# A change to a kernel

A Trainium2 kernel in raw Bass. Each change is traced through the code before it is run; then its result is given, and at the end why.

## The inputs

From the reference program:

~~~python
D_MODEL = 1024
BATCH = 1
SEQ = 512
DEPTH = 1
GRID_W = 64
D_MIX = D_MODEL
EPS = 1e-6
CONV_W = 256
CONV_K = 3
NA_HEADS = 4
NA_DH = 64
NA_W = NA_HEADS * NA_DH
NA_KH = 8
NA_KW = 16
GDN_HEADS = 4
GDN_DK = 128
GDN_DV = 128
GDN_W = GDN_HEADS * GDN_DV
GDN_CONV_K = 3
GDN_CHUNK = 64
GDN_QKV = 2 * GDN_HEADS * GDN_DK + GDN_W
IN_SPLITS = (CONV_W, CONV_W, CONV_W, NA_W, NA_W, NA_W, GDN_QKV, GDN_W, 2 * GDN_HEADS, 2 * GDN_HEADS)
D_IN = 3 * CONV_W + 3 * NA_W + GDN_QKV + GDN_W + 4 * GDN_HEADS
N_GROUPS = 4
EXPERTS_PER_GROUP = 8
N_EXPERTS = N_GROUPS * EXPERTS_PER_GROUP
TOP_K = 2
D_EXPERT = 512
MOE_BLOCK = 256
CHUNK = 64
GM_BLOCK = 128
GM_GROUP_DIM = 128
GM_WIDTH = D_MODEL
GM_GROUPS = GM_WIDTH // GM_GROUP_DIM
HG_DK = 128
HG_DV = 128
HG_HEADS = D_MODEL // 128
HG_KWIDTH = HG_HEADS * HG_DK
HG_WIDTH = HG_HEADS * HG_DV
HG_CHUNK = 16
D_FF = -((-8 * D_MODEL) // (3 * 256)) * 256
PLE_DIM = 256
ALPHA = (2.0 * DEPTH) ** 0.25
BETA = (8.0 * DEPTH) ** -0.25
def setup_inputs(seed=0):
    out = dict(first_inputs(seed))
    for name, value in second_inputs(seed + 1).items():
        if name != "x":
            out[name + "_2"] = value
    for name, value in third_inputs(seed + 2).items():
        if name != "x":
            out[name + "_3"] = value
    return out
def setup_inputs(seed=0):
    import zlib
    import numpy as np
    out = dict(_drawn_inputs(seed))
    spreads = {}
    factors = {'gdn_norm_w': 2.909,
     'router_group_b': 4.058,
     'router_expert_b': 3.47,
     'post_norm1_3': 8.0,
     'conv_b_3': 2.783,
     'conv_ln_g_3': 2.692,
     'conv_b_out_3': 2.743,
     'lambda_q1_3': 8.0,
     'lambda_k1_3': 6.316,
     'head_norm_3': 3.004,
     'pre_norm2_3': 2.756}
    for name, (base, spread) in spreads.items():
        noise = np.random.default_rng([zlib.crc32(name.encode()), seed]).standard_normal(out[name].shape)
        drawn = base * np.exp(spread * noise) if base else spread * noise
        out[name] = __import__('jax').numpy.asarray(drawn.astype(out[name].dtype))
    for name, factor in factors.items():
        out[name] = (out[name] * factor).astype(out[name].dtype)
    return out
~~~

## The kernel

This version passes the check below. Parts that the changes do not touch are left out, as marked.

~~~python
from contextlib import ExitStack
import concourse.bass as bass
from concourse import mybir
ALU = mybir.AluOpType
ACT = mybir.ActivationFunctionType
AX_X = mybir.AxisListType.X
F32 = mybir.dt.float32
R = mybir.dt.float32r
I32 = mybir.dt.int32
U32 = mybir.dt.uint32
P = 128
T = 512
TT = T // P
# ... lines 14 to 26 left out
N_BLK = N_EXP + N_SPILL + 1
N_PAIR = N_BLK // 2
# ... lines 29 to 191 left out
def build(nc, w, out):
    L, order = plan(w)
    ctx = ExitStack()
    with ctx:
        sems = {}
        def sem(name):
            if name not in sems:
                sems[name] = ctx.enter_context(nc.semaphore(name))
            return sems[name]
# ... lines 201 to 229 left out
        A = overlaid("A", [P, 48, T], [48 - PARTS_FROM], PARTS_FROM)
# ... lines 231 to 235 left out
        bank = [ctx.enter_context(nc.psum_tensor(f"bank{i}", [P, 512], F32)) for i in range(8)]
# ... lines 237 to 341 left out
        def split_high(act, s, high, rhs=None, rhs_high=None):
# ... lines 343 to 346 left out
            if rhs is not None:
                act.activation(parts(rhs_high(s.q % 2)), rhs, ACT.Copy)
            act.activation(parts(s.shaped(high(s.q % 2))), s.raw(), ACT.Copy).then_inc(sem("split_high"), 1)
# ... lines 350 to 432 left out
        def high_of(act, dst, src):
            return act.activation(parts(dst), src, ACT.Copy)
# ... lines 435 to 538 left out
        W = lambda i: A[:, i, :]
# ... lines 540 to 615 left out
        def sum_apart_act(act, g):
            act.wait_ge(sem("sums_ready"), g.release[1])
            j = 4 * (g.c0 // 512)
            act.activation(mod_raw[:, j:j + 4], bank[7][:, 0:4], ACT.Copy).then_inc(sem("sums_read"), 1)
        def ada_act(act, g, first=False):
            b = read_tile(act, g.first_tile, first)
            j = 4 * (g.c0 // 512)
            act.activation(mod_raw[:, j:j + 4], b[:, 0:4], ACT.Copy).then_inc(sem("tile_read"), 1)
# ... lines 624 to 719 left out
        def in_act(act):
# ... lines 721 to 728 left out
            for j, tile in enumerate(gdn_tiles):
                split(j + 4)
                if j == 9:
                    act.wait_ge(sem(f"ring_loaded{ab_in.slot}"), 16 * ab_in.load)
                    act.activation(parts(ab_high), ring_tile(ab_in), ACT.Copy).then_inc(sem("ab_high"), 1)
                b = read_tile(act, tile, j == 0)
                act.activation(W(12 + j), b[:], ACT.Copy).then_inc(sem("tile_read"), 1)
# ... lines 736 to 741 left out
            act.activation(ab_rows, b[0:16, :], ACT.Copy).then_inc(sem("tile_read"), 1)
            b = read_tile(act, kv.first_tile)
            act.activation(W(8), b[:], ACT.Copy).then_inc(sem("tile_read"), 1)
            sum_apart_act(act, L["ada6"][0])
            act.wait_ge(sem("ab_turned"), 1)
            act.activation(small[:, 16:80], bank[6][:, 0:64], ACT.Copy).then_inc(sem("ab_here"), 1)
            gdn_softplus_act(act)
            b = read_tile(act, kv.first_tile + 1)
            act.activation(W(9), b[:], ACT.Copy).then_inc(sem("tile_read"), 1)
            split(XQ_AT, XQ_AT + 1)
            for t in range(TT):
                b = read_tile(act, kv.first_tile + 2 + t)
                act.activation(nv[:, t, :], b[:, 0:256], ACT.Copy).then_inc(sem("tile_read"), 1)
# ... lines 755 to 757 left out
            for i, (dst, tile) in enumerate(zip((4, 5, 6, 7, 0, 1, 2, 3), tiles_of(*L["xq_in"], *L["cc_in"]))):
# ... lines 759 to 763 left out
                act.activation(W(dst), b[:], ACT.Copy).then_inc(sem("tile_read"), 1)
# ... lines 765 to 891 left out
        def na_act(act):
            def copy_t(v):
                act.wait_ge(*seen("na_turned", v + 1))
                for s in range(2):
                    ins = act.activation(probs2_t(v, s), turn_bank(s)[:], ACT.Copy)
                ins.then_inc(signal("na_probs_t"), 1)
            def evacuate(v):
# ... lines 899 to 902 left out
                act.activation(W(2 + i)[:, q * P:(q + 1) * P], bank[7 * (1 - v % 2)][:, 0:P], ACT.Copy)\
# ... lines 904 to 987 left out
        def gdn_sums_act(act):
            act.wait_ge(*seen("gate_sums", 1))
            act.activation(small[:, 160:192], bank[4][:, 0:32], ACT.Copy).then_inc(signal("gate_exp"), 1)
# ... lines 991 to 1035 left out
        def gdn_turn_act(act):
            act.wait_ge(*seen("l2_done", 2 * GH))
            for a in range(2):
                ins = act.activation(h[:, 4 * a:4 * a + 4, :].rearrange("p a (g n) -> p (a g) n", n=P), spread(sq("ident"), 16), ACT.Copy, scale=0.0)
            ins.then_inc(sem("intra_zeroed"), 1)
            for i in range(2 * TT):
                act.wait_ge(*seen("kv_turned", i + 1))
                if i < TT:
                    act.activation(W(28 + i), bank[6 + i % 2][:], ACT.Copy).then_inc(signal("kv_tokens"), 1)
                else:
                    lo, hi = 2 * (i - TT), 2 * (i - TT) + 1
                    act.activation(v_step(lo)[OWN[0], :], bank[6 + i % 2][OWN[0], :], ACT.Copy)
                    act.activation(v_step(hi)[OWN[1], :], bank[6 + i % 2][OWN[1], :], ACT.Copy)\
# ... lines 1049 to 1166 left out
        def inverse_act(act, b, d, k):
# ... lines 1168 to 1170 left out
            if got:
                act.wait_ge(*seen("inv_pe", inv_pe_at(b, d, k)))
                act.activation(s(got[0]), got[1], ACT.Copy).then_inc(signal("inv_act"), 1)
# ... lines 1174 to 1292 left out
        def scan_act(act):
            for i in range(GN):
                if i == 1:
                    act.wait_ge(*seen("scan_zero", 2))
                for g in range(2):
# ... lines 1298 to 1300 left out
                    for jj in range(2):
                        j = 2 * g + jj
                        ins = act.activation(v_new[:, j * P:(j + 1) * P], bank[g][:, (2 + jj) * P:(3 + jj) * P], ACT.Copy,
# ... lines 1304 to 1309 left out
                for g in range(2):
                    act.wait_ge(*seen("scan_o", 2 * i + g + 1))
                    act.activation(step_out(i)[:, PAIR(g)], bank[2 + g][:, 0:2 * P], ACT.Copy)\
# ... lines 1313 to 1326 left out
                if j:
                    mixed_low(3 + j)
            mixed_low(7)
        def gdn_out_act(act):
            for j in range(GH):
                act.wait_ge(*seen("gdn_sum", j + 1))
                act.activation(W(16 + j), W(12 + j), ACT.Square).then_inc(signal("gdn_squared"), 1)
            act.preload_act_table(ACT.Ln)
            for j in range(GH):
                act.wait_ge(*seen("gdn_summed", j + 1))
                act.activation(W(20 + j), bank[4 + j][:], ACT.Ln, bias=eps, scale=1.0 / GD)\
                    .then_inc(sem("gdn_logged"), 1)
            act.wait_ge(sem("gdn_logged"), GH)
            for j in range(GH):
                act.activation(W(20 + j), W(20 + j), ACT.Exp, scale=-0.5).then_inc(signal("gdn_std"), 1)
            for j in range(GH):
                act.wait_ge(*seen("y_gdn", j + 1))
                high_of(act, mixed_high(4 + j), W(12 + j)).then_inc(sem("mixed_high"), 1)
        def gdn_out_pe(pe):
            pe.wait_ge(*seen("scan_out", 2 * GN))
            for j in range(GH):
                pe.wait_ge(*seen("gdn_squared", j + 1))
                pe.matmul(bank[4 + j][:], sq("ones"), W(16 + j), start=True, stop=True).then_inc(signal("gdn_summed"), 1)
        def out_pe(pe):
            project_split(pe, out_slices, out_high, mixed_high, lambda k: W(MIXED[k]),
                          first=lambda k: pe.wait_ge(sem("mixed_split"), k + 1),
                          behind=lambda k: norm_sum(pe, "n2", k, TMP))
            norm_sum(pe, "n2", KD - 1, TMP)
        def out_act(act):
            for j in range(KD):
                if j + 2 < len(out_slices):
                    split_high(act, out_slices[j + 2], out_high)
                act.wait_ge(sem("tile_read"), L["out"][0].first_tile + j + 1)
                norm_square(act, "n2", j, X(j), TMP)
        def add_gated(dve, gs, gate, n):
            for j, tile in enumerate(tiles_of(*gs)):
                if j + 2 < len(out_slices):
                    split_low(dve, out_slices[j + 2], out_high)
                b = read_tile(dve, tile, j == 0)
                dve.scalar_tensor_tensor(X(j), b[:], gate(j), X(j), ALU.mult, ALU.add)\
                    .then_inc(sem("tile_read"), 1)
        route_w = A[:, 32, 0:288].rearrange("p (k n) -> p k n", k=KD)
        grp8 = A[:, 33, 0:32]
        gmax8 = A[:, 33, 32:64]
        gidx8 = A[:, 33, 64:96].bitcast(U32)
        emax8 = A[:, 33, 96:128]
        eidx8 = A[:, 33, 128:160].bitcast(U32)
        gsel = A[:, 33, 160:176]
        gneg = A[:, 33, 176:192]
        gexp = A[:, 33, 192:208]
        gtop = A[:, 33, 208:212]
        gid = A[:, 33, 212:216]
        eid = A[:, 33, 216:224]
        r1 = A[:, 33, 224:228]
        r2 = A[:, 33, 228:232]
        gates = A[:, 33, 232:240]
        rank = A[:, 33, 240:248]
        over = A[:, 33, 248:256]
        slot_of = A[:, 33, 256:264]
        pos = A[:, 33, 264:272]
        up_to = A[:, 33, 272:280]
        tok_id = A[:, 33, 296:300]
        n_spill = A[:, 33, 304:336]
        spill_end = A[:, 33, 336:368]
        spill_start = A[:, 33, 368:400]
        by_rank = lambda i: A[:, 37, 32 * i:32 * i + 32]
        r_bonus, r_key, r_order, r_light, r_fold, r_extra, r_off, r_over, r_place = (by_rank(i) for i in range(9))
        of_expert = A[:, 37, 288:384]
        step64 = A[:, 37, 384:392]
# ... lines 1396 to 1406 stand in the diff
        last_pair_i = A[0:1, 33, 417:418].bitcast(I32)
        logits = A[:, 34, 0:144]
        el = A[:, 34, 144:272]
        ohs = A[:, 34, 272:400]
        ohs_before = A[:, 32, 288:448]
        table_f = A[:, 34, 400:448]
        table_i = A[0:1, 34, 448:496].bitcast(I32)
        oh = A[:, 35, 0:256]
        prod = A[:, 35, 256:512]
        slot_tok = A[:, 36, 0:N_PAIR].bitcast(U32)
        slot_cur = A[:, 36, 64:66].bitcast(U32)
# ... lines 1418 to 1424 stand in the diff
            for k in range(KD):
                pe.wait_ge(*norm_at("n2", "out", k + 1))
                mm = pe.matmul(bank[5][0:36, :], route_w[:, k, :], Hn(k), start=(k == 0), stop=(k == KD - 1))
            mm.then_inc(sem("logit_rows"), 1)
            for i in range(2 * TT):
                if i == 1:
                    pe.wait_ge(sem("logit_rows_here"), 1)
                    for t in range(TT):
                        mm = pe.transpose(bank[4][:, 36 * t:36 * t + 36], logit_rows[:, t * P:(t + 1) * P],
                                          sq("ident")[0:36, 0:36])
                    mm.then_inc(sem("logits_here"), 1)
                if i >= 2:
                    pe.wait_ge(sem("tok_rows_ready"), i - 1)
                for k in range(4):
                    kk = 4 * (i % 2) + k
                    mm = pe.transpose(bank[6 + i % 2][:, k * P:(k + 1) * P], Hn(kk)[:, (i // 2) * P:(i // 2 + 1) * P],
                                      sq("ident"))
                mm.then_inc(signal("tok_turned"), 1)
            pe.wait_ge(*seen("route_oh", 1))
            pe.matmul(bank[4][:, 0:160], sq("ones"), ohs_before, start=True, stop=False)
            mm = pe.matmul(bank[4][:, 0:128], sq("before"), ohs, start=False, stop=True)
            mm.then_inc(signal("route_cum"), 1)
            pe.wait_ge(sem("route_keys"), 1)
            pe.matmul(bank[5][:, 64:96], sq("ones")[0:32, :], r_above[0:32, :], start=True, stop=True)\
                .then_inc(sem("route_ranked"), 1)
            pe.wait_ge(sem("route_places"), 1)
            pe.matmul(bank[5][:, 96:128], sq("ones")[0:32, :], r_table[0:32, :], start=True, stop=True)\
                .then_inc(sem("route_tabled"), 1)
            keep_busy(pe, 6, 0)
            pe.wait_ge(sem("first_hot"), 1)
            pe.wait_ge(sem("tok_rows_ready"), 2 * TT)
            for k in range(KD):
                for t in range(TT):
                    mm = pe.matmul(bank[2 + k // 4][:, (k % 4) * P:(k % 4 + 1) * P], tok_row(t)[:, k:D:KD],
                                   first_hot(t), start=(t == 0), stop=(t == TT - 1))
                if k % 4 == 3:
                    mm.then_inc(sem("first_rows"), 1)
            pe.wait_ge(*seen("route_place", 1))
            for i in range(2 * TT):
                mm = pe.matmul(bank[5][:, 0:2 * N_PAIR], on_pos(i), on_both(i), start=(i == 0), stop=(i == 2 * TT - 1))
            mm.then_inc(signal("slot_tokens"), 1)
        def tokens_act(act):
            act.wait_ge(*seen("y_gdn", GH))
            rw = A[:, 32, 0:288].rearrange("p (k n) -> p k n", k=KD)
            act.dma_start(rw[:, :, 0:4], w["router_group_w"].rearrange("(k p) n -> p k n", p=P))\
                .then_inc(sem("route_in"), 16)
            act.dma_start(rw[:, :, 4:36], w["router_expert_w"].rearrange("(k p) n -> p k n", p=P))\
                .then_inc(sem("route_in"), 16)
        def tokens_act2(act):
            act.wait_ge(sem("logit_rows"), 1)
            act.activation(logit_rows, bank[5][0:36, :], ACT.Copy).then_inc(sem("logit_rows_here"), 1)
            for i in range(2 * TT):
                if i == 5:
# ... lines 1478 to 1487 stand in the diff
            step = ordered(dve, "route_dve")
            iota = square_iota
            dve.tensor_scalar(step64, iota[:, 0:8], float(CAP), None, ALU.mult)
            dve.tensor_scalar(step128, iota[:, 0:N_PAIR + 1], float(P), None, ALU.mult)
            dve.tensor_scalar(up128, iota, float(P), None, ALU.subtract)
            step(dve.tensor_scalar(r_bonus, iota[:, 0:32], -1.0, None, ALU.mult))
            for i, far in enumerate((1.0, -1.0)):
                dve.memset(r_bonus[:, i:i + 1], far * 2.0 ** 20)
            for t in range(TT):
                step(dve.tensor_scalar(tok_id[:, t:t + 1], part_id[:, 0:1], float(P * t), None, ALU.add))
            dve.wait_ge(sem("logits_here"), 1)
            raw = bank[4][:, 0:144].rearrange("p (t n) -> p t n", t=TT)
            rg, re = row("router_group_b", 4), row("router_expert_b", 32)
            t4 = lambda ap: ap.rearrange("p (t n) -> p t n", t=TT)
            step(dve.tensor_tensor(t4(logits[:, 0:16]), raw[:, :, 0:4], spread(rg, TT), ALU.add))
            step(dve.tensor_tensor(t4(logits[:, 16:144]), raw[:, :, 4:36], spread(re, TT), ALU.add))
            step(dve.memset(grp8, -BIG))
            step(dve.tensor_copy(t4(grp8)[:, :, 0:4], t4(logits[:, 0:16])))
            for t in range(TT):
                s8 = slice(8 * t, 8 * t + 8)
                step(dve.max(gmax8[:, s8], grp8[:, s8]))
                step(dve.max_index(gidx8[:, s8], gmax8[:, s8], grp8[:, s8]))
            step(dve.tensor_copy(gid, t4(gidx8)[:, :, 0]))
            step(dve.tensor_tensor(t4(gsel), spread(iota[:, 0:4], TT), spread(gid, 4, at=2), ALU.is_equal))
            dve.tensor_tensor(t4(gexp), t4(logits[:, 0:16]), spread(t4(gmax8)[:, :, 0], 4, at=2),
                              ALU.subtract).then_inc(signal("route_sub"), 1)
            dve.wait_ge(*seen("route_exp", 1))
            step(dve.tensor_reduce(gtop, t4(gexp), AX_X, ALU.add))
            step(dve.reciprocal(gtop, gtop))
            step(dve.tensor_scalar(gneg, gsel, BIG, BIG, ALU.mult, ALU.subtract))
            g8 = lambda ap: ap.rearrange("p (g n) -> p g n", n=EPG)
            step(dve.tensor_tensor(g8(el), g8(logits[:, 16:144]), spread(gsel, EPG, at=2), ALU.mult))
            step(dve.tensor_tensor(g8(el), g8(el), spread(gneg, EPG, at=2), ALU.add))
            for t in range(TT):
                s8 = slice(8 * t, 8 * t + 8)
                step(dve.max(emax8[:, s8], el[:, 32 * t:32 * t + 32]))
                step(dve.max_index(eidx8[:, s8], emax8[:, s8], el[:, 32 * t:32 * t + 32]))
            step(dve.tensor_copy(eid.rearrange("p (t n) -> p t n", t=TT), t4(eidx8)[:, :, 0:2]))
            dve.tensor_tensor(r1, t4(emax8)[:, :, 1], t4(emax8)[:, :, 0], ALU.subtract).then_inc(signal("route_diff"), 1)
            e32 = lambda ap: ap.rearrange("p (s n) -> p s n", n=32)
            step(dve.tensor_tensor(e32(oh), spread(iota[:, 0:32], 8), spread(eid, 32, at=2), ALU.is_equal))
            ohk = oh.rearrange("p (t k n) -> p t k n", t=TT, k=2)
            step(dve.tensor_tensor(t4(ohs), ohk[:, :, 0, :], ohk[:, :, 1, :], ALU.add))
            ob = lambda t: ohs_before[:, 32 * t:32 * t + 32]
            oc = lambda t: ohs[:, 32 * t:32 * t + 32]
            dve.memset(ob(0), 0.0)
            step(dve.tensor_copy(ob(1), oc(0)))
            for t in range(2, TT):
                step(dve.tensor_tensor(ob(t), ob(t - 1), oc(t - 1), ALU.add))
            dve.tensor_tensor(ob(TT), ob(TT - 1), oc(TT - 1), ALU.add).then_inc(signal("route_oh"), 1)
            dve.wait_ge(*seen("route_exp", 2))
            step(dve.tensor_scalar(r2, r1, 1.0, None, ALU.add))
            step(dve.reciprocal(r2, r2))
            step(dve.tensor_tensor(gates[:, 0:4], r2, gtop, ALU.mult))
            step(dve.tensor_tensor(gates[:, 4:8], gates[:, 0:4], r1, ALU.mult))
            dve.wait_ge(*seen("route_cum", 1))
            pk = prod.rearrange("p (t k n) -> p t k n", t=TT, k=2)
            for k in range(2):
                step(dve.tensor_tensor(pk[:, :, k, :], ohk[:, :, k, :], t4(bank[4][:, 0:128]), ALU.mult))
            step(dve.tensor_reduce(rank, e32(prod), AX_X, ALU.add))
            cnt = bank[4][:, 128:160]
            step(dve.scalar_tensor_tensor(r_key, cnt, 32.0, r_bonus, ALU.mult, ALU.add))
            step(dve.tensor_tensor(r_own, r_key, sq("ident")[:, 0:32], ALU.mult))
            step(dve.tensor_reduce(r_column, r_own, AX_X, ALU.add))
            dve.tensor_scalar(r_above, r_key, r_column, None, ALU.is_lt).then_inc(sem("route_keys"), 1)
            dve.wait_ge(sem("route_ranked"), 1)
            r_order = bank[5][:, 64:96]
            step(dve.tensor_scalar(r_light, r_order, 15.5, None, ALU.is_gt))
            step(dve.tensor_scalar(r_fold, r_order, -1.0, 15.5, ALU.mult, ALU.add))
            step(dve.scalar_tensor_tensor(r_fold, r_order, 15.5, r_fold, ALU.subtract, ALU.max))
            step(dve.scalar_tensor_tensor(r_place, r_fold, -2.0, r_light, ALU.mult, ALU.add))
            step(dve.tensor_scalar(r_place, r_place, float(N_EXP - 1), None, ALU.add))
            step(dve.tensor_tensor(r_own, r_place, sq("ident")[:, 0:32], ALU.mult))
            step(dve.tensor_reduce(r_column, r_own, AX_X, ALU.add))
            dve.tensor_scalar(r_table, iota[:, 0:32], r_column, tok_id[:, 0:1], ALU.is_equal, ALU.mult)\
                .then_inc(sem("route_places"), 1)
            step(dve.tensor_scalar(r_extra, r_fold, 15.0 - N_UNEVEN, CAP / 2.0, ALU.is_gt, ALU.mult))
            step(dve.scalar_tensor_tensor(r_extra, r_fold, 15.0, r_extra, ALU.is_lt, ALU.mult))
            step(dve.scalar_tensor_tensor(r_off, r_extra, float(CAP), r_light, ALU.add, ALU.mult))
            step(dve.scalar_tensor_tensor(r_over, r_light, 2.0 * CAP, r_extra, ALU.mult, ALU.add))
            base, away, above = (of_expert[:, 32 * i:32 * i + 32] for i in range(3))
            step(dve.scalar_tensor_tensor(above, r_off, -2.0, r_over, ALU.mult, ALU.add))
            step(dve.scalar_tensor_tensor(base, r_fold, -float(P), r_off, ALU.mult, ALU.add))
            dve.wait_ge(sem("route_tabled"), 1)
            dve.tensor_copy(table_i[:, 0:32], bank[5][0:1, 96:128]).then_inc(sem("route_table"), 1)
            step(dve.scalar_tensor_tensor(r_over, cnt, float(CAP), above, ALU.subtract, ALU.subtract))
            step(dve.tensor_tensor(prod.rearrange("p (e n) -> p e n", n=8), spread(r_over, 8, at=2), spread(step64, 32),
                                   ALU.is_gt))
            step(dve.tensor_reduce(n_spill, prod.rearrange("p (e n) -> p e n", n=8), AX_X, ALU.add))
            step(dve.tensor_tensor_scan(spill_end, sq("ones")[:, 0:32], n_spill, 0.0, ALU.mult, ALU.add))
            step(dve.tensor_tensor(spill_start, spill_end, n_spill, ALU.subtract))
            step(dve.scalar_tensor_tensor(away, spill_start, float(CAP), above, ALU.mult, ALU.subtract))
            step(dve.tensor_tensor(away, away, base, ALU.subtract))
            each = wide[:, 0:768].rearrange("p (s a n) -> p s a n", s=8, a=3)
            step(dve.tensor_tensor(each, spread(e32(oh), 3, at=2),
                                   spread(of_expert.rearrange("p (a n) -> p a n", a=3), 8), ALU.mult))
            got = of_token.rearrange("p (s a) -> p s a", s=8)
            step(dve.tensor_reduce(got, each, AX_X, ALU.add))
            step(dve.scalar_tensor_tensor(over, rank, float(CAP), got[:, :, 2], ALU.subtract, ALU.is_ge))
            step(dve.tensor_tensor(over, over, got[:, :, 1], ALU.mult))
            step(dve.scalar_tensor_tensor(slot_of, rank, 15.5 * P, got[:, :, 0], ALU.add, ALU.add))
            step(dve.tensor_tensor(slot_of, slot_of, over, ALU.add))
            for t in range(TT):
                step(dve.tensor_scalar(first_hot(t), iota, slot_of[:, 2 * t:2 * t + 1], None, ALU.is_equal))
            for t in range(TT):
                ins = dve.scalar_tensor_tensor(first_hot(t), iota, slot_of[:, 2 * t + 1:2 * t + 2], first_hot(t),
                                               ALU.is_equal, ALU.add)
            ins.then_inc(sem("first_hot"), 1)
            reach = reached.rearrange("p (s n) -> p s n", s=8)
# ... lines 1597 to 1604 stand in the diff
            step(dve.tensor_tensor(pair_all, reach[:, :, 0:N_PAIR], reach[:, :, 1:N_PAIR + 1], ALU.subtract))
            for k in range(2):
                step(dve.tensor_tensor(by_kind(gate_all)[:, :, k, :], by_kind(pair_all)[:, :, k, :],
                                       spread(gates[:, 4 * k:4 * k + 4], N_PAIR, at=2), ALU.mult))
            tok2 = spread(spread(tok_id, 2, at=2), N_PAIR, at=3)
            dve.tensor_tensor(by_kind(pair_all), by_kind(pair_all), tok2, ALU.mult).then_inc(signal("route_place"), 1)
            step(dve.tensor_scalar(n_pairs, iota[:, 0:8], 2.0, None, ALU.mult))
            step(dve.tensor_scalar(n_pairs, n_pairs, spill_end[:, 31:32], None, ALU.is_lt))
            step(dve.tensor_reduce(rank[:, 0:1], n_pairs, AX_X, ALU.add))
            step(dve.tensor_scalar(pairs_i, rank[0:1, 0:1], float(N_EXP // 2), None, ALU.add))
            step(dve.tensor_scalar(last_pair_i, rank[0:1, 0:1], float(N_EXP // 2 - 1), None, ALU.add))
            dve.wait_ge(*seen("slot_tokens", 1))
            step(dve.tensor_copy(slot_pairs.rearrange("p (i c) -> p c i", c=2),
                                 bank[5][:, 0:2 * N_PAIR].rearrange("p (c i) -> p c i", c=2)))
# ... lines 1619 to 1625 stand in the diff
            dve.tensor_copy(table_i[:, 32:48], row0(table_f)[:, 32:48]).then_inc(sem("route_table"), 1)
        moe_w = lambda s, i: (ring[:, i, :] if s == 0 and i < 3 else
                              ring[:, 3, :] if i == 0 else
                              A[:, 8 * (i - 1):8 * i, :].rearrange("p a n -> p (a n)"))
        rows_in = A[:, 16:18, :].rearrange("p a n -> p (a n)")
        rows_t = A[:, 20:22, :].rearrange("p a n -> p (a n)")
        moe_y_hi = A[:, 28:30, :].rearrange("p a n -> p (a n)")
        moe_y_lo = A[:, 30:32, :].rearrange("p a n -> p (a n)")
        slot_hot, token_row = W(25), W(27)
        COMB_BANK = (6, 0, 1, 7)
        moe_first = lambda s: (h[:, :, :] if s == 0 else A[:, 38:46, :]).rearrange("p a n -> p (a n)")
        EVEN = ((0, slice(0, CAP)), (1, slice(CAP, P)))
        UNEVEN = tuple((i // 3, slice(32 * i, 32 * i + 32)) for i in range(4))
        hid, gate_act, hid_t = W(24), W(26), W(23)
        def pairs(eng):
            eng.wait_ge(*seen("route_done", 1))
            return eng.value_load(pairs_i, min_val=N_EXP // 2, max_val=N_PAIR)
        def moe_sync(sp):
            mats = [w[f"expert_w{i}"].rearrange(f"e (p k) n -> e p (k n)", p=P) for i in (1, 3, 2)]
            def load(j, s, e):
                sp.dma_start(moe_w(s, j), e).then_inc(sem(f"moe_w{j}{s}"), 16)
            sp.wait_ge(sem("tile_ready"), L["out"][-1].first_tile + 4)
            for s, j in ((0, 0), (1, 0), (0, 1), (0, 2), (1, 2), (1, 1)):
                load(j, s, mats[j][s])
            sp.wait_ge(sem("route_table"), 1)
            def experts(i):
                return [sp.value_load(table_i[:, bass.ds(2 * i + s, 1)], min_val=0, max_val=N_EXP - 1)
                        for s in range(2)]
            def matrix(j, e):
                return mats[j][bass.ds(e, 1), :, :].rearrange("e p n -> (e p) n")
            def loads(j, es, after):
                sp.wait_ge(sem(f"moe_{('gated', 'upped', 'downed')[j]}"), after)
                for s in range(2):
                    load(j, s, matrix(j, es[s]))
            es = experts(1)
            sp.wait_ge(*seen("tok_turned", 2 * TT))
            for s in range(2):
                sp.dma_start(moe_first(s), matrix(0, es[s])).then_inc(sem(f"moe_first{s}"), 16)
            loads(0, experts(2), 1)
            sp.wait_ge(*seen("route_done", 1))
            last = sp.value_load(last_pair_i, min_val=N_EXP // 2 - 1, max_val=N_PAIR - 1)
            sp.wait_ge(sem("route_table"), 2)
            loads(1, es, 1)
            loads(2, es, 1)
            with sp.Fori(2, last) as i:
                es = experts(i)
                loads(1, es, i)
                loads(2, es, i)
                loads(0, experts(i + 1), i + 1)
            es = experts(last)
            loads(1, es, last)
            loads(2, es, last)
        def moe_pool(pool):
            n = pairs(pool)
            pool.wait_ge(sem("tok_out"), 16)
            pool.sem_inc(sem("moe_rows_turned"), 1)
            with pool.Fori(1, n) as i:
                pool.wait_ge(sem("moe_rows_turned"), i)
                pool.tensor_copy(slot_cur[:, 0:1], slot_tok[:, bass.ds(i, 1)]).then_inc(sem("moe_idx"), 1)
                pool.wait_ge(sem("moe_idx"), i)
                pool.sem_inc(sem("moe_gathers"), 1)
                pool.indirect_dma_start(rows_in, None, tok_rows, bass.IndirectOffsetOnAxis(ap=slot_cur[:, 0:1], axis=0))\
                    .then_inc(sem("moe_rows"), 16)
        def moe_pe(pe):
            pe.sem_inc(sem("moe_comb"), 8)
            def comb(i, outs):
                if outs[0] == 0:
                    pe.wait_ge(sem("moe_y_lo"), i)
                for o in outs:
# ... lines 1695 to 1746 left out
            pair(N_UNEVEN + 1, UNEVEN, EVEN)
            with pe.Fori(N_UNEVEN + 2, n) as i:
                pair(i, EVEN, EVEN)
            down(n, EVEN)
            comb(n, range(KD))
        gain_mean = lambda k: A[:, 18 + k // 4, (k % 4) * P:(k % 4 + 1) * P]
        rstd3, square3 = W(42), W(43)
        def moe_dve(dve):
            n = pairs(dve)
            dve.sem_inc(sem("moe_hid"), 1)
            dve.sem_inc(sem("moe_added"), 11)
            for k in range(KD):
                dve.tensor_scalar(gain_mean(k), sq("mean"), col("final_norm_w", k), None, ALU.mult)
            dve.wait_ge(sem("first_rows"), 2)
            dve.wait_ge(sem("tok_out"), 16)
            for c in range(TT):
                ins = dve.tensor_scalar(head(token_row, c), sq("iota"), float(P * c), None, ALU.add)
            ins.then_inc(sem("moe_token"), 1)
            dve.wait_ge(sem("moe_token"), 1)
            def gate(i):
                dve.wait_ge(sem("moe_silu"), i + 1)
                dve.wait_ge(sem("moe_upped"), i + 1)
                dve.tensor_tensor(hid, gate_act, bank[5][:], ALU.mult).then_inc(sem("moe_hid"), 1)
            def hid_copy(i):
                dve.wait_ge(sem("moe_hid_turned"), i)
                dve.tensor_copy(hid_t, bank[6][:]).then_inc(sem("moe_hid_t"), 1)
            def outward(i):
                hid_copy(i)
                dve.wait_ge(sem("moe_comb"), 8 * i)
                dve.tensor_copy(slot_now, slot_pairs[:, bass.ds(2 * i - 2, 2)]).then_inc(sem("moe_now"), 1)
                dve.wait_ge(sem("moe_now"), i)
                dve.tensor_scalar(parts(slot_hot), token_row, slot_now[:, 0:1], None, ALU.is_equal)
                dve.wait_ge(sem("moe_y_hi"), i)
                for c in range(2):
                    s = slice(c * T, (c + 1) * T)
                    ins = dve.scalar_tensor_tensor(parts(moe_y_lo[:, s]), bank[c][:], slot_now[:, 1:2],
                                                   parts(moe_y_hi[:, s]), ALU.mult, ALU.subtract)
                ins.then_inc(sem("moe_y_lo"), 1)
            def add(i, outs, last=False):
                for o in outs:
                    dve.wait_ge(sem("moe_comb"), 8 * i + (o + 1))
                    dve.scalar_tensor_tensor(X(o), bank[COMB_BANK[o % 4]][:], mod[:, 40 + o:41 + o], X(o),
                                             ALU.mult, ALU.add).then_inc(sem("moe_added"), 1)
                    if last:
                        dve.wait_ge(sem("moe_added"), 8 * i + (o + 4))
                        dve.sem_inc(signal("x_moe"), 1)
            gate(0)
            with dve.Fori(1, n) as i:
                outward(i)
                add(i, range(4))
                gate(i)
                add(i, range(4, KD))
            outward(n)
            add(n, range(KD), last=True)
        def moe_act(act):
            act.sem_inc(sem("moe_rows_t"), 1)
            def rows_copy(i):
                act.wait_ge(sem("moe_rows_turned"), i + 1)
                for c in range(2):
                    ins = act.activation(rows_t[:, c * T:(c + 1) * T], bank[2 + c][:], ACT.Copy)
                ins.then_inc(sem("moe_rows_t"), 1)
            def silu(i):
                act.wait_ge(sem("moe_gated"), i + 1)
                act.wait_ge(sem("moe_hid"), i + 1)
                act.activation(gate_act, bank[4][:], ACT.Silu).then_inc(sem("moe_silu"), 1)
            def out(i):
                act.wait_ge(sem("moe_downed"), i)
                act.wait_ge(sem("moe_now"), i)
                for c in range(2):
                    ins = act.activation(parts(moe_y_hi[:, c * T:(c + 1) * T]), bank[c][:], ACT.Copy, scale=slot_now[:, 1:2])
# ... lines 1817 to 1823 stand in the diff
            n = pairs(act)
            with act.Fori(1, n) as i:
                rows_copy(i)
                out(i)
                silu(i)
            out(n)
            act.sem_inc(sem("moe_written"), 1)
        def combine_pe(pe):
            for k in range(KD):
                pe.wait_ge(*seen("x_moe", k + 1))
                mm = pe.matmul(bank[5][:], gain_mean(k), X(k), start=(k == 0), stop=(k == KD - 1))
            mm.then_inc(sem("norm_mean"), 1)
            for i in range(4):
                pe.wait_ge(sem("n3_paired"), i + 1)
                mm = pe.matmul(bank[6][:], sq("mean"), n3_square(2 * i), start=(i == 0), stop=(i == 3))
            mm.then_inc(sem("norm_summed"), KD)
        n3_square, ln0_square = (lambda k: W(k)), (lambda k: W(8 + k))
        def sum_apart(pe, n, squares, out):
            for k in range(KD):
                pe.wait_ge(*norm_at(n, "squared", k + 1))
                pe.matmul(out[:], sq("mean"), squares(k), start=(k == 0), stop=(k == KD - 1))\
                    .then_inc(sem("norm_summed"), 1)
        def n3_act(act):
            for k in range(KD):
                act.wait_ge(*seen("x_moe", k + 1))
                act.activation(n3_square(k), X(k), ACT.Square).then_inc(sem("norm_squared"), 1)
        def n3_ln0_act(act):
            act.preload_act_table(ACT.Ln)
            for k in range(KD):
                act.wait_ge(*norm_at("ln0", "centered", k + 1))
                act.activation(ln0_square(k), X(k), ACT.Square).then_inc(sem("norm_squared"), 1)
            norm_root(act, "n3", rstd3, eps, bank[6][:])
            for s in gm_slices[:2]:
                split_high(act, s, gm_high)
        square_iota = square[:, SQ["iota"], :]
        part_id = square[:, SQ["part"], :]
        TMP = lambda i: W(44 + i)
        n1_sq, n1_r = (lambda i: W(12 + i)), W(14)
        def block1_sync(sp):
            sp.dma_start(vecs[:, 0:N_COLS], w["vectors"]).then_inc(sem("vectors_in"), 16)
            load_weights(sp, order[:1])
            sp.dma_start(x[:, :, :], w["x"]).then_inc(sem("x_in"), 16)
            load_weights(sp, order[1:8])
            bias_loads(sp)
            load_weights(sp, order[8:L["out"][-1].index + 1])
            moe_sync(sp)
        def load_weights(sp, gs):
            for g in gs:
                if g.held:
                    name, v = g.held.release
                    sp.wait_ge(sem(name), v)
                if g.also:
                    name, v = g.also
                    sp.wait_ge(sem(name) if isinstance(name, str) else name, v)
                sp.dma_start(ring_tile(g), g.src).then_inc(sem(f"ring_loaded{g.slot}"), 16)
        def block1_pe(pe):
            ada = L["ada"]
            pe.wait_ge(sem("squares_in"), 16)
            sum_pe(pe, ada[0])
            norm_pe(pe, "n1", X, n1_sq)
            sum_pe(pe, ada[1])
            ada_pe(pe, ada[2])
            sum_pe(pe, ada[3])
            in_pe(pe)
            na_pe(pe)
            gdn_norm_pe(pe)
            ada_rest_pe(pe)
            gdn_turn_pe(pe)
            mask_rows_pe(pe, 0)
# ... lines 1893 to 2115 left out
        def gmlp_act(act):
# ... lines 2117 to 2133 left out
            for j, tile in enumerate(tiles_of(*L["wa2"])):
                split_high(act, gm_slices[18 + j], gm_high)
                b = read_tile(act, tile)
                act.activation(W(j), b[:], ACT.Copy).then_inc(sem("tile_read"), 1)
# ... lines 2138 to 2387 left out
        def hg_act(act):
# ... lines 2389 to 2401 left out
            def out_copy(j):
                act.wait_ge(*seen("hg_o", j + 1))
                act.activation(W(24 + j), bank[5][:], ACT.Copy).then_inc(signal("hg_out"), 1)
            exps_within(0)
            exps_between(0)
            for j, tile in enumerate(tiles_of(*L["g2"])):
# ... lines 2408 to 2416 left out
                act.activation(W(16 + j), bank[6][:], ACT.Copy).then_inc(signal("hg_ktok"), 1)
# ... lines 2418 to 2501 left out
        def ffn2_act(act):
            for j, tile in enumerate(tiles_of(*L["pg2"])):
# ... lines 2504 to 2508 left out
                if j == 3:
                    for k in range(2):
                        act.wait_ge(*seen("p_turned", k + 1))
                        act.activation(p_t(k), bank[6 + k][:], ACT.Copy).then_inc(signal("p_ready"), 1)
# ... lines 2513 to 2726 left out
        def in3_act(act):
# ... lines 2728 to 2739 left out
            for n, tile in enumerate(rope_tiles):
# ... lines 2741 to 2744 left out
                act.activation(W(14 + n % 2), b[:], ACT.Copy).then_inc(sem("tile_read"), 1)
            for j, g in enumerate(L["v3"]):
                for i in range(3):
                    split_next(32 + 4 * j + i)
                for t in range(TT):
                    b = read_tile(act, g.first_tile + t)
                    act.activation(v3_tok(t)[:, 512 * j:512 * j + 512], b[:], ACT.Copy).then_inc(sem("tile_read"), 1)
# ... lines 2752 to 2908 left out
        def diff_act(act):
# ... lines 2910 to 2919 left out
            def copy_t(u):
# ... lines 2921 to 2924 left out
                act.activation(probs_t(u)[:, 0:n], bank[0][:, 0:n], ACT.Copy).then_inc(signal("diff_probs_t"), 1)
            def rows_of(u):
# ... lines 2927 to 2932 left out
                act.activation(att_rows(q)[:, i * P:(i + 1) * P], o, ACT.Copy, scale=r)
# ... lines 2934 to 3065 left out
        def ff2_out(act, half):
            for j, tile in enumerate(tiles_of(*L["ff2"])[4 * half:4 * half + 4]):
# ... lines 3068 to 3070 left out
                act.activation(W(32 + 4 * half + j), b[:], ACT.Copy).then_inc(sem("tile_read"), 1)
# ... lines 3072 to 3075 left out
        def out3_act(act):
# ... lines 3077 to 3079 left out
            for j, tile in enumerate(tiles_of(*L["wo3"])):
# ... lines 3081 to 3084 left out
                act.activation(W(16 + j), b[:], ACT.Copy).then_inc(sem("tile_read"), 1)
# ... lines 3086 to 3178 left out
        def final_act(act):
            for i in range(2 * TT):
                act.wait_ge(sem("final_turned"), i + 1)
                act.activation(W(i), bank[4 + i % 4][:], ACT.Copy).then_inc(sem("final_copied"), 1)
# ... lines 3183 to 3292 left out
~~~

## The check

Each version is built for the chip and then run in the instruction-level simulator with its race detector on. The run must end, and the outputs must be finite and agree with the reference within bounds. A version can fail by a data race, a semaphore race, a deadlock, NaN or inf, wrong values, a read of memory that it has not written, or a refusal by the build. The simulator fills memory that was never written with NaN and refuses most reads of bytes that still belong to an earlier tile.

## Change 1, to the kernel above

~~~diff
--- before.py
+++ after.py
@@ -1396,11 +1396,11 @@
         step128 = A[:, 37, 392:417]
         up128 = A[:, 31, 0:P]
         of_token = A[:, 31, P:P + 24]
-        wide = A[:, 28:30, :].rearrange("p a n -> p (a n)")
+        wide = A[:, 20:22, :].rearrange("p a n -> p (a n)")
         reached = A[:, 31, 160:360]
         r_above, r_table = A[:, 31, 384:416], A[:, 31, 416:448]
         r_own, r_column = A[:, 31, 448:480], A[:, 31, 480:481]
-        tok_row = lambda t: A[:, 20 + 2 * t:22 + 2 * t, :].rearrange("p a n -> p (a n)")
+        tok_row = lambda t: A[:, 22 + 2 * t:24 + 2 * t, :].rearrange("p a n -> p (a n)")
         first_hot = lambda t: A[:, 30, t * P:(t + 1) * P]
         n_pairs = A[:, 33, 400:408]
         pairs_i = A[0:1, 33, 416:417].bitcast(I32)
@@ -1418,7 +1418,7 @@
         slot_pairs = A[:, 36, 128:128 + 2 * N_PAIR]
         slot_now = A[:, 36, 192:194]
         on_pos = lambda i: A[:, 16 + i // 4, (i % 4) * P:(i % 4 + 1) * P]
-        on_both = lambda i: A[:, 28:30, i * 32:i * 32 + N_PAIR]
+        on_both = lambda i: A[:, 18:20, i * 32:i * 32 + N_PAIR]
         logit_rows = A[0:36, 30, :]
         def tokens_pe(pe):
             pe.wait_ge(sem("route_in"), 32)
@@ -1478,10 +1478,10 @@
                     act.wait_ge(*seen("route_sub", 1))
                     act.activation(gexp, gexp, ACT.Exp).then_inc(signal("route_exp"), 1)
                 act.wait_ge(*seen("tok_turned", i + 1))
-                act.activation(W(20 + i), bank[6 + i % 2][:], ACT.Copy).then_inc(sem("tok_rows_ready"), 1)
+                act.activation(W(22 + i), bank[6 + i % 2][:], ACT.Copy).then_inc(sem("tok_rows_ready"), 1)
             act.wait_ge(sem("tok_rows_ready"), 2 * TT)
             act.dma_start(tok_rows.rearrange("(t p) n -> p t n", p=P),
-                          A[:, 20:28, :].rearrange("p (t a) n -> p t (a n)", t=TT)).then_inc(sem("tok_out"), 16)
+                          A[:, 22:30, :].rearrange("p (t a) n -> p t (a n)", t=TT)).then_inc(sem("tok_out"), 16)
             act.wait_ge(*seen("route_diff", 1))
             act.activation(r1, r1, ACT.Exp).then_inc(signal("route_exp"), 1)
         def route_dve(dve):
@@ -1597,8 +1597,8 @@
             step(dve.tensor_tensor(reach, spread(slot_of, N_PAIR + 1, at=2), spread(step128, 8), ALU.is_ge))
             step(dve.tensor_reduce(up_to, reach, AX_X, ALU.add))
             step(dve.scalar_tensor_tensor(pos, up_to, -float(P), slot_of, ALU.mult, ALU.add))
-            pair_all = A[:, 28, 0:256].rearrange("p (i n) -> p i n", i=2 * TT)[:, :, 0:N_PAIR]
-            gate_all = A[:, 29, 0:256].rearrange("p (i n) -> p i n", i=2 * TT)[:, :, 0:N_PAIR]
+            pair_all = A[:, 18, 0:256].rearrange("p (i n) -> p i n", i=2 * TT)[:, :, 0:N_PAIR]
+            gate_all = A[:, 19, 0:256].rearrange("p (i n) -> p i n", i=2 * TT)[:, :, 0:N_PAIR]
             by_kind = lambda ap: ap.rearrange("p (t k) n -> p t k n", k=2)
             dve.tensor_tensor(A[:, 16:18, :].rearrange("p a n -> p (a n)").rearrange("p (i n) -> p i n", n=P),
                               spread(up128, 2 * TT), spread(pos, P, at=2), ALU.is_equal)
@@ -1619,7 +1619,7 @@
             dve.tensor_copy(slot_tok, bank[5][:, 0:N_PAIR]).then_inc(signal("route_done"), 1)
             dve.wait_ge(*seen("route_done", 1))
             row0 = lambda ap: ap[0:1]
-            e32s = row0(wide)[:, 0:512].rearrange("p (s n) -> p s n", n=32)
+            e32s = A[0:1, 30, :].rearrange("p (s n) -> p s n", n=32)
             step(dve.tensor_tensor(e32s, spread(row0(iota)[:, 0:16], 32, at=2), spread(row0(spill_end), 16), ALU.is_ge))
             step(dve.tensor_reduce(row0(table_f)[:, 32:48], e32s, AX_X, ALU.add))
             step(dve.tensor_scalar(row0(table_f)[:, 32:48], row0(table_f)[:, 32:48], float(N_EXP - 1), None, ALU.min))
@@ -1817,7 +1817,7 @@
                 ins.then_inc(sem("moe_y_hi"), 1)
             act.wait_ge(sem("tok_out"), 16)
             for c in range(2):
-                act.wait_ge(sem("first_rows"), 2)
+                act.wait_ge(sem("first_rows"), c + 1)
                 ins = act.activation(rows_t[:, c * T:(c + 1) * T], bank[2 + c][:], ACT.Copy)
             ins.then_inc(sem("moe_rows_t"), 1)
             silu(0)
~~~

### Trace

1. The hunks, in order.
 - `wide` moves from A slots 28:30 to 20:22.
 - `tok_row(t)` moves from 20+2t to 22+2t, so t = 0..3 covers 22..29.
 - `on_both` moves from 28:30 to 18:20.
 - ACT's copies of the turned rows go to `W(22 + i)`, i = 0..7, slots 22..29; the `tok_out` DMA source becomes `A[:, 22:30, :]`.
 - `pair_all` and `gate_all` move to slots 18 and 19.
 - `e32s` moves from row 0 of `wide` to row 0 of slot 30.
 - The first `rows_t` copies wait `first_rows` for c + 1 (1, then 2) instead of 2 twice; banks 2 and 3.

2. Do the new names agree between writer and reader? Trips of ACT: i = 0 writes slot 22, i = 1 slot 23, i = 3 slot 25, i = 7 slot 29. `tok_row(0)` reads 22:24 and `tok_row(3)` reads 28:30. The DMA view `"p (t a) n -> p t (a n)"` over eight slots gives t = 4, a = 2, the same pairs. PE waits `sem("tok_rows_ready"), 2 * TT` = 8, and so does the DMA. The strided read `[:, k:D:KD]` still covers 1024 columns. All bytes are written under the same layout.

3. `pair_all` takes columns 0:256 of slot 18 as 8 groups of 32, keeping N_PAIR; `gate_all` does so in slot 19. `step128` takes columns 392:417, which is 25 = N_PAIR + 1, so N_PAIR = 24 and fits in 32. `on_both(i)` reads columns 32i..32i+24 of both slots: pair from 18, gate from 19. For i = 7 that is 224..248. PE waits `*seen("route_place", 1)`, incremented by the last write of `pair_all`; the `gate_all` writes before it go through `step`. The matmul output has 48 columns of bank 5, as before.

4. Who held slots 18 and 19 earlier? ACT squares `W(12 + j)` into `W(16 + j)`, and PE reads those for `gdn_summed`. DVE reaches `pair_all` only after `route_cum`, `route_ranked` and `route_tabled`, all raised by PE long after it had issued and completed those matmuls; the TensorE page of the Trainium skill states that matmuls complete in program order. So the old squares are free.

5. Who takes 18 and 19 next? `gain_mean(k)` is slots 18 + k // 4, that is 18 and 19, and `moe_dve` writes it before its own `first_rows` wait. Can this overwrite `on_both` while PE still reads it? DVE has passed `dve.wait_ge(*seen("slot_tokens", 1))` in `route_dve`, and that increment rides on the last matmul with i = 2 * TT - 1. All eight reads are over. The same wait orders it after `gate_all` and `pair_all` writes, since PE could only start after them. This collision closes on that wait. The pool's `rows_in` is 16:18 and does not reach 18.

6. `wide` in 20:22. `each` uses columns 0:768, slot 20 and half of slot 21. Earlier users include ACT's `W(20 + j)` (log and exp of the norm) and DVE's reading of them before `y_gdn`. DVE's write of `each` follows `route_tabled`, which follows logits from the out projection, which followed `mixed_high` copies that wait `y_gdn`. Nothing in the new token phase writes 20 or 21 until `rows_t`.

7. `rows_t` is 20:22 as well. Can ACT write it while DVE still reads `each`? The reader is the stepped `tensor_reduce(got, each, ...)`, before `slot_of` and before `first_hot`. PE waits `first_hot` 1 before the first-row matmuls, and ACT waits `first_rows` at least 1. So the reduction is over before `rows_t[:, 0:512]` (slot 20) is written, and slot 21 follows at `first_rows` 2.

8. With the wait at 1, does the copy meet an unfinished bank or input? PE: k = 0..3 fill `bank[2]` quarter by quarter, and k == 3 increments to 1; k = 4..7 fill `bank[3]`, and k == 7 increments to 2. ACT at c = 0 reads bank 2 only, while PE writes bank 3. The PSUM page of the Trainium skill says collisions are per bank and quadrant, so different banks are safe. Would c = 0 overwrite tokens that k = 4..7 still read? Before the change slot 20 was `tok_row(0)`; now `tok_row` begins at 22, so `rows_t` and the tokens are disjoint. Both increments come from PE in order, so no wait is ambiguous. `moe_rows_t` is still raised on the second copy.

9. Could the old `e32s` place have clashed with that earlier copy, and does the new place clash with something else? `e32s` in slot 30 row 0 overlaps `first_hot` and `logit_rows`. `logit_rows` is read by PE transposes early. `first_hot` is read by the 32 first-row matmuls, issued before the `slot_tokens` group. DVE writes `e32s` after `slot_tokens` and `route_done`; matmuls complete in order, so those reads are finished. The shape is [1, 512] = 16 x 32, matching the operands. It is reduced under `step` before anything else. `moe_y_lo` is 30:32, written later by DVE itself in `outward`, after PE signals that depend on much later work. `reached` and `r_table` lie in slot 31, untouched.

10. Slots 28 and 29 are now tokens. Their early write comes at i = 6, 7 after `tok_turned` 7 and 8, which PE raises after all of its norm "n2" waits and out projection, so PE readers of whatever stood there are done. The lines giving `mixed_high`'s slots are left out, but its reader on PE is `project_split`, earlier in that queue. The next writer is ACT's `out(1)` into `moe_y_hi`. ACT has passed `act.wait_ge(sem("tok_out"), 16)` and, at c = 1, `first_rows` 2. So both the DMA and the matmuls have read slot 28:30.

11. The other reusers of 22..27: `hid_t` 23, `hid` 24, `slot_hot` 25, `gate_act` 26, `token_row` 27. DVE waits `first_rows` 2 and `tok_out` 16 before `token_row`, so 23, 24, 25 and 27 follow. ACT's `silu(0)` writes 26 after the same two waits. The tile numbers shifted, but these waits cover all token slots.

12. The weights use A 0:16, h, the ring and 38:46; no new slot is among them. `moe_first(0)` into h still waits `tok_turned` 8. No operand changed engine, memory or dtype, and no allocation grew. The semaphore counts per kernel are unchanged, so no wait loses its increment.

13. Weighing: the riskiest new access is ACT's copy into slot 20 at `first_rows` 1. It closes on `first_hot` following the `got` reduction and on `tok_row` starting at slot 22. The next riskiest, `gain_mean` over `on_both`, closes on the `slot_tokens` wait. No fault was found; what remains is the chance of an unseen line using 18:20 or 28:30 during routing. The forecast is that the version passes.

Verdict before the run: it passes the check (chance of passing: 88 in 100).

### Result

The version passed the check.

## Why change 1 passed

A near version failed with a data race:

~~~text
RaceCondition: Single-core race (core 0)
WRITE(A) without proper synchronization with prior op READ(A) which is PE instruction #2598, but this WRITE is only synchronized with PE instructions through #2597.
Prior Instruction I-3620 :  PE Matmult out=[dt.float32@bank3_set:[[512, 128], [1, 128]]] in=[dt.float32@A_set+15360:[[24576, 128], [1, 128]], dt.float32@A_set+10244:[[24576, 128], [8, 128]]] start_tensor_calc=True stop_tensor_calc=False tile_size=(128, 128) tile_position=(0, 0) 
Current Instruction I-13900 : ACT Activation wait:S[first_rows]>=1 out=[dt.float32@A_set+10240:[[24576, 128], [1, 512]]] in=[dt.float32@bank2_set:[[512, 128], [1, 512]], 0, 1, 0] func=ActivationFunctionType.Copy 
~~~

From that version to this one (the hunks that bear on the fault; 2 others are left out):

~~~diff
--- before.py
+++ after.py
@@ -1397,9 +1397,9 @@
         up128 = A[:, 31, 0:P]
         of_token = A[:, 31, P:P + 24]
-        wide = A[:, 28:30, :].rearrange("p a n -> p (a n)")
+        wide = A[:, 20:22, :].rearrange("p a n -> p (a n)")
         reached = A[:, 31, 160:360]
         r_above, r_table = A[:, 31, 384:416], A[:, 31, 416:448]
         r_own, r_column = A[:, 31, 448:480], A[:, 31, 480:481]
-        tok_row = lambda t: A[:, 20 + 2 * t:22 + 2 * t, :].rearrange("p a n -> p (a n)")
+        tok_row = lambda t: A[:, 22 + 2 * t:24 + 2 * t, :].rearrange("p a n -> p (a n)")
         first_hot = lambda t: A[:, 30, t * P:(t + 1) * P]
         n_pairs = A[:, 33, 400:408]
@@ -1479,8 +1479,8 @@
                     act.activation(gexp, gexp, ACT.Exp).then_inc(signal("route_exp"), 1)
                 act.wait_ge(*seen("tok_turned", i + 1))
-                act.activation(W(20 + i), bank[6 + i % 2][:], ACT.Copy).then_inc(sem("tok_rows_ready"), 1)
+                act.activation(W(22 + i), bank[6 + i % 2][:], ACT.Copy).then_inc(sem("tok_rows_ready"), 1)
             act.wait_ge(sem("tok_rows_ready"), 2 * TT)
             act.dma_start(tok_rows.rearrange("(t p) n -> p t n", p=P),
-                          A[:, 20:28, :].rearrange("p (t a) n -> p t (a n)", t=TT)).then_inc(sem("tok_out"), 16)
+                          A[:, 22:30, :].rearrange("p (t a) n -> p t (a n)", t=TT)).then_inc(sem("tok_out"), 16)
             act.wait_ge(*seen("route_diff", 1))
             act.activation(r1, r1, ACT.Exp).then_inc(signal("route_exp"), 1)
@@ -1620,5 +1620,5 @@
             dve.wait_ge(*seen("route_done", 1))
             row0 = lambda ap: ap[0:1]
-            e32s = row0(wide)[:, 0:512].rearrange("p (s n) -> p s n", n=32)
+            e32s = A[0:1, 30, :].rearrange("p (s n) -> p s n", n=32)
             step(dve.tensor_tensor(e32s, spread(row0(iota)[:, 0:16], 32, at=2), spread(row0(spill_end), 16), ALU.is_ge))
             step(dve.tensor_reduce(row0(table_f)[:, 32:48], e32s, AX_X, ALU.add))
~~~

The riskiest access is ACT's first copy into `rows_t[:, 0:512]`, which is A slot 20, now released by `first_rows` 1. PE reaches 1 after k = 3, while the matmuls for k = 4 to 7 still read every `tok_row(t)`. The line that keeps this right is `tok_row = lambda t: A[:, 22 + 2 * t:24 + 2 * t, :]`: the tokens occupy slots 22 to 29, and `rows_t` occupies 20 and 21. The copy reads bank 2 while PE writes bank 3.

The near version left `tok_row(0)` at slots 20 and 21. Its message fits exactly. The write starts at element 10240 = 20 x 512 after `S[first_rows]>=1`. The read starts at 10244 with step 8 and feeds `bank3`, so it is k = 4, t = 0, the first matmul after that increment. The rule, from the message, is that a write must be ordered after the earlier read of the same bytes; a wait for 1 covers PE only through #2597.

`wide` takes slots 20 and 21, but its `each` is reduced into `got` before `first_hot`, which PE awaits. The later `e32s` comes after `route_done`, unordered with ACT's copy, so leaving it in `wide` would likely race (not run). It sits in slot 30, whose `first_hot` readers precede `slot_tokens`.

The trace in hindsight. The forecast was right. Step 8 decided it: it asked whether the c = 0 copy would overwrite tokens that k = 4 to 7 still read, and closed on `tok_row` starting at 22. That is the pair in the near version's message. Step 7 closed the other user of slot 20, the reduction into `got`.

Step 9 asks whether the old `e32s` place clashed and leaves that half unanswered: after `wide` moved, ACT's copy into slot 20 is the access that would meet it.

Steps 3 and 7 lean on the left-out `ordered`; steps 4, 6 and 10 lean on left-out earlier users and block order. The pass settles for the simulator the doubt in step 13 about unseen users during routing; it settles nothing about the chip.

To carry over. When a wait is lowered to an earlier increment of the same producer, list what the producer's remaining instructions still read, and check that the released write misses those bytes as well as the output bank. When scratch moves into the freed space, check each later use of that scratch against the earlier release too.
